# A change to a kernel

A Trainium2 kernel in raw Bass. Each change is traced through the code before it is run; then its result is given, and at the end why.

## The inputs

From the reference program:

~~~python
D_MODEL = 1024
BATCH = 1
SEQ = 1024
DEPTH = 1
CHUNK = 64
N_BRANCH = 3
BRANCH_WIDTH = D_MODEL // 2
POOL_WINDOWS = (2, 4, 8, 16)
N_POOL_GROUPS = len(POOL_WINDOWS)
POOL_GROUP = BRANCH_WIDTH // N_POOL_GROUPS
CONV_K = 3
SB_HEAD_DIM = 64
SB_HEADS = BRANCH_WIDTH // SB_HEAD_DIM
Q_BLOCK = 128
RMS_EPS = 1e-6
IN_SIZES = (BRANCH_WIDTH,) * 10 + (N_BRANCH * D_MODEL,)
N_IN = sum(IN_SIZES)
GRID_W = 64
CTX_LEN = 256
MLA_HEADS = 8
MLA_Q_RANK = 256
MLA_KV_RANK = 256
MLA_NOPE = 64
MLA_ROPE = 32
MLA_V = 64
MLA_SCALE = (MLA_NOPE + MLA_ROPE) ** -0.5
RET_HEADS = 4
RET_DK = 128
RET_DV = 128
RET_CHUNK = 128
D_FF = 2816
CONV_WIDTH = 3
ROPE_BASE = 10000.0
EPS = 1e-6
MLA_WIDTH = MLA_HEADS * MLA_V
RET_WIDTH = RET_HEADS * RET_DV
MIX_WIDTH = MLA_WIDTH + RET_WIDTH
IN_SIZES_2 = (MLA_Q_RANK, MLA_KV_RANK, MLA_ROPE, RET_HEADS * RET_DK, RET_HEADS * RET_DK, RET_WIDTH, RET_WIDTH)
IN_SPLITS = tuple(int(v) for v in np.cumsum(IN_SIZES_2)[:-1])
def setup_inputs(seed=0):
    out = dict(first_inputs(seed))
    for name, value in second_inputs(seed + 1).items():
        if name != "x":
            out[name + "_2"] = value
    return out
def setup_inputs(seed=0):
    import zlib
    import numpy as np
    out = dict(_drawn_inputs(seed))
    spreads = {}
    factors = {'conv_b': 8.0,
     'ctx_2': 3.283,
     'c_ctx_2': 2.7,
     'b_ada_2': 3.52,
     'g_norm1_2': 8.0,
     'g_q_2': 8.0,
     'w_uq_2': 5.086,
     'g_kv_2': 8.0,
     'g_ret_2': 8.0,
     'g_norm2_2': 8.0,
     'conv_b_2': 8.0,
     'g_final_2': 2.827}
    for name, (base, spread) in spreads.items():
        noise = np.random.default_rng([zlib.crc32(name.encode()), seed]).standard_normal(out[name].shape)
        drawn = base * np.exp(spread * noise) if base else spread * noise
        out[name] = __import__('jax').numpy.asarray(drawn.astype(out[name].dtype))
    for name, factor in factors.items():
        out[name] = (out[name] * factor).astype(out[name].dtype)
    return out
~~~

## The kernel

This version passes the check below. Parts that the changes do not touch are left out, as marked.

~~~python
from contextlib import ExitStack, contextmanager
import numpy as np
import concourse.bass as bass
from concourse import mybir
F32 = mybir.dt.float32
F32R = mybir.dt.float32r
ACT = mybir.ActivationFunctionType
ALU = mybir.AluOpType
AX = mybir.AxisListType
P = 128
S = 1024
CTX = 256
SC = S + CTX
# ... lines 14 to 16 left out
BT = W // P
NCH = S // 512
UNIT = 1024
EPS = 1e-6
POOL_WINDOWS = (2, 4, 8, 16)
HD = 64
PAIRS = BT
MLA_SCALE = 96.0 ** -0.5
RET_SCALE = 128.0 ** -0.5
RH = 4
NC = S // P
NCC = CTX // P
# ... lines 29 to 66 left out
def rope_tables():
# ... lines 68 to 75 left out
    half = []
# ... lines 77 to 81 left out
    mla = np.zeros((P, S))
# ... lines 83 to 85 left out
class At:
    def __init__(self, base, per=0, i=None):
        self.base, self.per, self.i = base, per, i
# ... lines 89 to 96 left out
    def half(self, extra=0):
        return self.base // 2 + extra if self.i is None else (self.per // 2) * self.i + (self.base // 2 + extra)
class Chain:
    def __init__(self, eng, sem):
        self.eng, self.sem, self.n, self.i, self.per, self.start = eng, sem, 0, None, 0, 0
    def value(self):
        return self.n if self.i is None else self.per * self.i + self.n
    def __call__(self, ins):
        self.n += 1
        ins.then_inc(self.sem, 1)
        self.eng.wait_ge(self.sem, self.value())
    @contextmanager
    def body(self, i, per, times):
        self.i, self.per, self.start = i, per, self.n
        yield
        assert self.n - self.start == per, f"{self.n - self.start} steps in a body of {per}"
        self.i, self.n = None, self.start + per * times
class Core:
    pass
STAGES = (
    ("sb", PAIRS, 4, 4),
    ("merge_sb", 2, 6, 8),
    ("pool", 2, 6, 6),
    ("merge_pool", 2, 6, 8),
    ("conv", BT, 4, 4),
    ("merge_conv", 2, 6, 8),
# ... lines 123 to 129 stand in the diff
    ("down", 1, 2, 8),
)
FIRST_UNIT, FIRST_TILE, _u, _t = {}, {}, 0, 2
for _name, _steps, _units, _tiles in STAGES:
    FIRST_UNIT[_name], FIRST_TILE[_name] = _u, _t
    _u, _t = _u + _steps * _units, _t + _steps * _tiles
NUNITS = _u
ADA = 4
ADA_STEP, _u = {}, 0
for _name, _steps, _, _ in STAGES:
    if _name in ("merge_sb", "pool", "merge_pool", "conv", "merge_conv"):
        ADA_STEP[_name] = _u
        _u += _steps
assert ADA * _u == 6 * DT
BLOCKS = [(qc, kb, a, max(0, kb - 4 * qc) * P)
# ... lines 145 to 150 stand in the diff
        with nc.sbuf_tensor(name, shape, dt) as t:
            return t
    with nc.sbuf_tensor(f"{name}_before", [P, int(kb * 256)], F32):
        with nc.sbuf_tensor(name, shape, dt) as t:
            pass
    return t
def lay_out(nc, ctx):
# ... lines 158 to 160 left out
    k.raw = place(nc, "weights_raw", 16, [P, 2, UNIT], F32)
# ... lines 162 to 170 left out
    k.idle = place(nc, "idle", 33.75, [P, 4], F32)
    B = 34
# ... lines 173 to 178 left out
    T = B + 96
# ... lines 180 to 209 left out
    k.py = place(nc, "pool_y", T2 + 24, [P, S], F32)
# ... lines 211 to 221 left out
    k.kpe = place(nc, "key_rotated", 148, [P, SC], F32)
# ... lines 223 to 231 left out
    k.kz = [[place(nc, f"ret_k_tokens_{d}_{p}", 148 + 10 * n + 5 * m, [P, NC + NCC, P], F32R)
             for m, p in enumerate(("hi", "lo"))] for n, d in enumerate(("fwd", "bwd"))]
    k.st = [[place(nc, f"ret_states_{d}_{p}", 148 + 10 * n + 5 * m, [P, NC, P], F32R)
             for m, p in enumerate(("hi", "lo"))] for n, d in enumerate(("fwd", "bwd"))]
    k.rvt = [place(nc, f"ret_v_tokens_{p}", 168 + 5 * m, [P, NC + NCC, P], F32R) for m, p in enumerate(("hi", "lo"))]
    k.rkf = [place(nc, f"ret_k_features_{p}", 178 + 4 * m, [P, S], F32R) for m, p in enumerate(("hi", "lo"))]
    k.rqf = [place(nc, f"ret_q_then_scores_{p}", 186 + 4 * m, [P, S], F32R) for m, p in enumerate(("hi", "lo"))]
    k.rxf = [place(nc, f"ret_q_decayed_{p}", 194 + 4 * m, [P, S], F32R) for m, p in enumerate(("hi", "lo"))]
    k.dec = place(nc, "ret_decays", 202, [P, 5, P], F32)
    k.zeta = place(nc, "ret_zeta", 204.5, [P, 4], F32)
    k.lg = place(nc, "log_gamma", 204.6875, [P, 4 * RH], F32)
    k.cqn = [place(nc, f"latent_q_{p}", 34 + 8 * m, [P, 2, S], F32R) for m, p in enumerate(("hi", "lo"))]
# ... lines 244 to 261 stand in the diff
    k.fg = place(nc, "ff_g", 170, [P, 2, S], F32)
    k.fs = place(nc, "ff_silu", 178, [P, S], F32)
    k.ps = ctx.enter_context(nc.psum_tensor("psum", [P, 8 * 512], F32))
    k.sems = {}
    def sem(name):
        if name not in k.sems:
            k.sems[name] = ctx.enter_context(nc.semaphore(name))
        return k.sems[name]
    k.sem = sem
    k.T, k.B = T, B
    k.x_ready = lambda eng, c: eng.wait_ge(sem(f"x_loaded{c // 512}"), 16)
    return k
def tile_bank(slot):
    return 1536 * slot
def one(t, i):
    return t[:, bass.ds(i, 1), :].rearrange("p a n -> p (a n)")
def f32(ap):
    return ap.bitcast(F32)
def three(pe, out, lhs, rhs, start, stop, loose=False, first=None):
    (lh, ll), (rh, rl) = lhs, rhs
    mm = pe.matmul(out, lh, rh, start=start, stop=False, skip_group_check=loose)
    if first is not None:
        mm.then_inc(first, 1)
    pe.matmul(out, lh, rl, start=False, stop=False, skip_group_check=loose)
    return pe.matmul(out, ll, rh, start=False, stop=stop, skip_group_check=loose)
def gemm_tile(k, pe, tile, unit, lhs, rhs, depth, width=S, new_unit=True, ready=None, by_chunk=False):
    if new_unit:
        pe.wait_ge(k.sem("weights_split"), unit.value(1))
    pe.wait_ge(k.sem(f"tile_read{tile.slot}"), tile.half(0))
    c0 = tile_bank(tile.slot)
    first = k.sem("unit_started") if new_unit else None
    chunks = [(c, min(512, width - c)) for c in range(0, width, 512)]
    if by_chunk:
        for n, (c, w) in enumerate(chunks):
            for i in range(depth):
                ready(i, n)
                mm = three(pe, k.ps[:, c0 + c:c0 + c + w], lhs(i), rhs(i, c, w), i == 0, i == depth - 1, first=first)
                first = None
        mm.then_inc(k.sem("tile_done"), 1)
        return
    for i in range(depth):
        if ready is not None:
            ready(i, 0)
        for c, w in chunks:
            (lh, ll), (rh, rl) = lhs(i), rhs(i, c, w)
            mm = pe.matmul(k.ps[:, c0 + c:c0 + c + w], lh, rh, start=i == 0, stop=False)
            if first is not None:
                mm.then_inc(first, 1)
                first = None
            pe.matmul(k.ps[:, c0 + c:c0 + c + w], lh, rl, start=False, stop=False)
        for c, w in chunks:
            (lh, ll), (rh, rl) = lhs(i), rhs(i, c, w)
            mm = pe.matmul(k.ps[:, c0 + c:c0 + c + w], ll, rh, start=False, stop=i == depth - 1)
    mm.then_inc(k.sem("tile_done"), 1)
def unit_block(k, slot, stride=P, base=0):
    return lambda i: (k.wh[:, slot, base + i * stride:base + i * stride + P],
                      k.wl[:, slot, base + i * stride:base + i * stride + P])
def act_of(h, l):
    return lambda i, c, w: (h[:, i, c:c + w], l[:, i, c:c + w])
def full_gemm(k, pe, tile, unit, **how):
    gemm_tile(k, pe, tile, unit, unit_block(k, unit.slot), act_of(k.hh, k.hl), DT, **how)
def ada_load(k, act, a, stage, i, j):
# ... lines 324 to 326 left out
    src = a.w_ada[n] if isinstance(n, int) else a.w_ada[bass.ds(n, 1)].rearrange("a p n -> (a p) n")
    act.dma_start(k.adaw[:, :], src).then_inc(k.sem("ada_loaded"), 16)
def ada_product(k, pe, stage, i, j):
# ... lines 330 to 333 left out
    for t in range(DT):
        mm = pe.matmul(k.ps[:, 3072 + 2 * j:3074 + 2 * j], k.adaw[:, P * t:P * t + P], k.scf[:, 2 * t:2 * t + 2],
                       start=t == 0, stop=t == DT - 1)
    mm.then_inc(k.sem("ada_used"), 1)
def ada_store(k, dve, stage, i):
    s = ADA_STEP[stage]
    dve.wait_ge(k.sem("ada_used"), ADA * i + (ADA * s + ADA + 1))
    dve.tensor_copy(k.mod[:, bass.ds(ADA * i + ADA * s, ADA), :],
                    k.ps[:, 3072:3072 + 2 * ADA].rearrange("p (t n) -> p t n", n=2)).then_inc(k.sem("ada_read"), 1)
def bank(k, tile, width=S, c=0):
    b = tile_bank(tile.slot) + c
    return k.ps[:, b:b + width]
def wait_tile(k, eng, tile):
    eng.wait_ge(k.sem("tile_done"), tile.value(-1))
def read_tile(k, ins, tile):
    return ins.then_inc(k.sem(f"tile_read{tile.slot}"), 1)
def at_stage(stage, what, i, j):
# ... lines 351 to 362 stand in the diff
    if last // 2 > first // 2:
        with sp.Fori(first // 2, last // 2) as r:
            for s in range(2):
                load(s, 2 * r + s, 2 * r + (s - 1))
    if last % 2 and last > first:
        load(0, last - 1, last - 2)
def split_unit(k, pool, s, loaded, ready, started):
    pool.wait_ge(k.sem(f"raw_loaded{s}"), loaded)
    if started is not None:
        pool.wait_ge(k.sem("unit_started"), started)
    pool.tensor_tensor(k.wh[:, s, :], k.raw[:, s, :], k.one32[:, 0:1].to_broadcast([P, UNIT]), ALU.mult
                       ).then_inc(k.sem("weights_hi"), 1)
    pool.wait_ge(k.sem("weights_hi"), ready)
    pool.tensor_tensor(k.wl[:, s, :], k.raw[:, s, :], f32(k.wh[:, s, :]), ALU.subtract
                       ).then_inc(k.sem("weights_split"), 1)
def split_weights(k, pool, first, last):
    if first % 2:
        split_unit(k, pool, 1, 16 * (first // 2) + 16, first + 1, first)
        first += 1
    with pool.Fori(first // 2, last // 2) as r:
        for s in range(2):
            split_unit(k, pool, s, 16 * r + 16, 2 * r + (s + 1), 2 * r + s)
    if last % 2:
        split_unit(k, pool, 0, 16 * (last // 2) + 16, last, last - 1)
# ... lines 387 to 396 left out
def square_scalar(k, act, n, src, c0, w, first, behind=0):
# ... lines 398 to 406 left out
    act.activation(dst, src, ACT.Square).then_inc(k.sem("square_done"), 1)
    n.q += 1
def square_add(k, eng, n, c0, w, first):
# ... lines 410 to 412 left out
    eng.wait_ge(k.sem("square_done"), n.q)
# ... lines 414 to 424 left out
def stat_root_scalar(k, act, n, chunks, features):
    for c0, w in chunks:
# ... lines 427 to 429 left out
        act.activation(k.root[:, :w], k.ps[:, 3072 + 512 * (n.c % 2):3072 + 512 * (n.c % 2) + w], ACT.Sqrt,
                       bias=EPS, scale=1.0 / features).then_inc(k.sem("stat_root"), 1)
# ... lines 432 to 457 left out
def apply_vector(k, dve, ap, src, gain, c0, w=512):
# ... lines 459 to 463 left out
def apply_scalar(k, act, ap, hi, bias=None, w=512):
# ... lines 465 to 469 left out
        act.activation(t, t, ACT.Identity, bias=bias).then_inc(k.sem("normed_biased"), 1)
        act.wait_ge(k.sem("normed_biased"), ap.biased)
    act.activation(hi, t, ACT.Copy).then_inc(k.sem("normed_hi"), 1)
def apply_low(k, pool, ap, hi, lo, w=512):
# ... lines 474 to 478 left out
def sb_tensor(k, pe):
    with pe.Fori(0, PAIRS) as i:
# ... lines 481 to 484 left out
        for t in range(NC):
            mm = pe.transpose(k.ps[:, 3072 + P * t:3072 + P * t + P], k.vy[:, P * t:P * t + P],
                              k.const[:, CONSTS["ident"]:CONSTS["ident"] + P])
        mm.then_inc(k.sem("sb_v_turned"), 1)
        for slot in range(2):
            last = at_stage("sb", "tile", i, 2 + slot)
            pe.wait_ge(k.sem(f"tile_read{last.slot}"), last.half(1))
        pe.wait_ge(k.sem("sb_v_split"), i + 1)
        for step in range(NB + LAG_OUT):
# ... lines 494 to 505 left out
            if 0 <= n < NB:
                qc, kb, a, off = BLOCKS[n]
                b = 3072 + 512 * a
                head = kb == 4 * qc + 3
# ... lines 510 to 537 left out
        def tile(j):
            t = at_stage("sb", "tile", i, j)
            wait_tile(k, act, t)
            return bank(k, t)
# ... lines 542 to 548 left out
        for step in range(NB + 6):
# ... lines 550 to 580 left out
    for step in range(2, NB + 6):
# ... lines 582 to 597 left out
        for j, (hi, lo, scale) in enumerate(((k.qh, k.ql, HD ** -0.5), (k.kh, k.kl, 1.0))):
# ... lines 599 to 605 left out
        for step in range(NB + LAG_OUT):
# ... lines 607 to 774 left out
        src, bufs, d = k.pv, [k.pa, k.pb], 1
# ... lines 776 to 886 left out
    for j, (first, v, g) in enumerate(((DT, 0, "g1"), (DT, 1, "g1"), (4 * DT, 0, "g2"))):
# ... lines 888 to 969 left out
    for j, width in enumerate(LATENTS):
        if j == 2:
            pe.wait_ge(k.sem("ctx_split"), 1)
        h2_gemm(k, pe, at_stage("latents", "tile", 0, j), at_stage("latents", "unit", 0, j), width,
                ready=None if j else ready, by_chunk=j == 0)
# ... lines 975 to 982 left out
        t = at_stage("latents", "tile", 0, j)
# ... lines 984 to 1020 left out
    t = at_stage("latents", "tile", 0, 4)
# ... lines 1022 to 1029 left out
RK, RV, RQ, RKT, RVT, RSC, RG, RDF, RDB, RO, RM, RVAR = range(12)
def ret_tensor(k, pe):
    ident = k.const[:, CONSTS["ident"]:CONSTS["ident"] + P]
# ... lines 1033 to 1037 left out
    with pe.Fori(0, RH) as i:
# ... lines 1039 to 1043 left out
        for j, width in ((RK, SC), (RV, SC), (RQ, S)):
            h2_gemm(k, pe, tile(j), at_stage("ret", "unit", i, j), width)
        for j, src, ready in ((RKT, k.rk, "ret_k_roped"), (RVT, k.rv, None)):
# ... lines 1047 to 1054 left out
            mm.then_inc(k.sem("tile_done"), 1)
# ... lines 1056 to 1059 left out
        mm.then_inc(k.sem("tile_done"), 1)
# ... lines 1061 to 1069 left out
            mm.then_inc(k.sem("tile_done"), 1)
# ... lines 1071 to 1081 left out
        mm.then_inc(k.sem("tile_done"), 1)
        for n, (j, pair) in enumerate(((RM, k.rxf), (RVAR, k.rkf))):
            b = begin(j)
            pe.wait_ge(k.sem("ret_stat_split"), 2 * i + (n + 1))
            for c in range(NCH):
                s = slice(512 * c, 512 * c + 512)
                pe.matmul(k.ps[:, b + 512 * c:b + 512 * c + 512], k.ones[:, :], pair[0][:, s], start=True, stop=False)
                mm = pe.matmul(k.ps[:, b + 512 * c:b + 512 * c + 512], k.ones[:, :], pair[1][:, s], start=False, stop=True)
            mm.then_inc(k.sem("tile_done"), 1)
def ret_scalar(k, act, a, ch):
# ... lines 1092 to 1096 left out
    with act.Fori(0, RH) as i, ch.body(i, 1, RH):
        tile = lambda j: at_stage("ret", "tile", i, j)
        lf, lb = k.lg[:, bass.ds(i, 1)], k.lg[:, bass.ds(i + RH, 1)]
        for src, dst, s in ((C("fwd"), k.dec[:, 0, :], lf), (C("bwd"), k.dec[:, 1, :], lb),
                            (C("xf"), k.dec[:, 3, :], lf), (C("xb"), k.dec[:, 4, :], lb),
                            (C("zf", 1), k.zeta[:, 0:1], lf), (C("zb", 1), k.zeta[:, 1:2], lb)):
# ... lines 1103 to 1114 left out
        for d in range(2):
            act.activation(k.kz[d][0][:, :, :], bank(k, tile(RKT), SC).rearrange("p (c n) -> p c n", n=P), ACT.Copy,
                           scale=k.zeta[:, 2 + d:3 + d]).then_inc(k.sem("ret_kz_hi"), 1)
# ... lines 1118 to 1137 left out
        read_tile(k, act.activation(k.rs[:, :, :], bank(k, tile(RVAR)).rearrange("p (c n) -> p c n", n=P), ACT.Sqrt,
                                    bias=EPS, scale=1.0 / P), tile(RVAR))
        act.wait_ge(k.sem("ret_out"), i + 1)
        act.dma_start(a.o_store[:, bass.ds(i + BT, 1), :].rearrange("p a n -> p (a n)"), k.rq[:, :]
                      ).then_inc(k.sem("ret_stored"), 16)
        act.wait_ge(k.sem("ret_stored"), 16 * i + 16)
        ch(act.activation(k.idle[:, 1:2], k.idle[:, 1:2], ACT.Copy))
def ret_vector(k, dve, ch):
# ... lines 1146 to 1149 left out
        ps = bank(k, t)
# ... lines 1151 to 1160 left out
    with dve.Fori(0, RH) as i, ch.body(i, PER, RH):
# ... lines 1162 to 1174 left out
        for d in range(2):
            dve.wait_ge(k.sem("ret_kz_hi"), 2 * i + 2)
            ins = dve.scalar_tensor_tensor(k.kz[d][1][:, :, :], kt, k.zeta[:, 2 + d:3 + d], f32(k.kz[d][0][:, :, :]),
# ... lines 1178 to 1191 left out
        dve.wait_ge(k.sem(f"tile_read{t.slot}"), t.half(1))
        for d, (j, x) in enumerate(((RDF, k.rxf), (RDB, k.rkf))):
# ... lines 1194 to 1198 left out
            dve.tensor_tensor(x[1][:, :], buf, f32(x[0][:, :]), ALU.subtract).then_inc(k.sem("ret_decayed_split"), 1)
# ... lines 1200 to 1202 left out
            order = list(range(NC)) if d == 0 else list(range(NC - 1, -1, -1))
# ... lines 1204 to 1207 left out
            for p, c in zip(order, order[1:]):
                ins = dve.scalar_tensor_tensor(k.rs[:, c, :], k.rs[:, p, :], g, inc(p), ALU.mult, ALU.add)
# ... lines 1210 to 1213 left out
            dve.wait_ge(k.sem(f"tile_read{t.slot}"), t.half(1))
# ... lines 1215 to 1219 left out
        dve.tensor_tensor(k.rxf[1][:, :], k.rq[:, :], f32(k.rxf[0][:, :]), ALU.subtract).then_inc(k.sem("ret_stat_split"), 1)
# ... lines 1221 to 1223 left out
        dve.wait_ge(k.sem(f"tile_read{t.slot}"), t.half(1))
        ch(dve.tensor_tensor(k.rv[:, 0:S], k.rt[:, :], k.rt[:, :], ALU.mult))
        dve.wait_ge(k.sem("ret_stat_hi"), 2 * i + 2)
        dve.tensor_tensor(k.rkf[1][:, :], k.rv[:, 0:S], f32(k.rkf[0][:, :]), ALU.subtract).then_inc(k.sem("ret_stat_split"), 1)
        t = tile(RVAR)
        dve.wait_ge(k.sem(f"tile_read{t.slot}"), t.half(1))
# ... lines 1230 to 1234 left out
        dve.wait_ge(k.sem("ret_stored"), 16 * i + 16)
def latents_back_sync(k, sp, a):
    t = at_stage("ret", "tile", RH - 1, RG)
    wait_tile(k, sp, t)
    sp.wait_ge(k.sem("latents_stored"), 48)
    for dst, src, name in ((k.cqr[:, :, :], a.cq_store, "cq"), (k.ckvr[:, :, :], a.ckv_store, "ckv"),
                           (k.kpr[64:96, :], a.kpe_store, "kpe")):
        sp.dma_start(dst, src).then_inc(k.sem(f"{name}_back"), 16)
# ... lines 1243 to 1249 stand in the diff
            pool.wait_ge(k.sem("latents_split"), n)
        one = k.one32[:, 0:1] if rows == P else k.one32[64:96, 0:1]
        pool.tensor_tensor(hi, src, one.to_broadcast([rows, w]), ALU.mult).then_inc(k.sem("latents_hi"), 1)
        pool.wait_ge(k.sem("latents_hi"), n + 1)
# ... lines 1254 to 1421 stand in the diff
        act.wait_ge(k.sem(f"o_back{i // 2 * 2}"), 16)
        act.activation(k.hh[:, i, :], k.outr[:, i, :], ACT.Copy).then_inc(k.sem("o_hi"), 1)
    for j in range(DT):
# ... lines 1425 to 1428 left out
    for c in range(NCH):
        for i in range(DT):
            apply_scalar(k, act, ap, k.hh[:, i, 512 * c:512 * c + 512], bias=k.mod[:, 3 * DT + i, 0:1])
def out2_vector(k, dve, n, ap):
    for m, i in enumerate(O_ORDER):
        dve.wait_ge(k.sem("o_hi"), m + 1)
        dve.tensor_tensor(k.hl[:, i, :], k.outr[:, i, :], f32(k.hh[:, i, :]), ALU.subtract).then_inc(k.sem("o_split"), 1)
    dve.wait_ge(k.sem("x1_back"), 16)
    for j in range(DT):
        t = at_stage("out2", "tile", 0, j)
        wait_tile(k, dve, t)
        dve.scalar_tensor_tensor(k.x[:, j, :], bank(k, t), k.mod[:, 2 * DT + j, 0:1], k.x[:, j, :],
                                 ALU.mult, ALU.add).then_inc(k.sem("x2_done"), 1)
# ... lines 1442 to 1458 left out
def up_tensor(k, pe, stage, i, ready=None):
# ... lines 1460 to 1467 left out
def up_scalar(k, act, stage, i, step):
    if stage == "ffn":
        act.wait_ge(k.sem("ff_split"), 2 * step)
# ... lines 1471 to 1516 left out
    up_tensor(k, pe, "up0", 0, ready)
# ... lines 1518 to 1525 left out
    split_scalar(k, act, 0, at_stage("up0", "tile", 0, 3))
# ... lines 1527 to 1542 left out
def end_vector(k, dve, n):
    for j in range(DT):
        t = at_stage("down", "tile", 0, j)
        wait_tile(k, dve, t)
        dve.scalar_tensor_tensor(k.x[:, j, :], bank(k, t), k.mod[:, 5 * DT + j, 0:1], k.x[:, j, :],
                                 ALU.mult, ALU.add).then_inc(k.sem("x3_done"), 1)
# ... lines 1549 to 1560 left out
def end_sync(k, sp, a):
    for c in range(NCH):
        s = slice(512 * c, 512 * c + 512)
        for h in range(2):
            sp.wait_ge(k.sem("finished"), DT * c + 4 * h + 4)
            sp.dma_start(a.out[:, 4 * h:4 * h + 4, s], k.outr[:, 4 * h:4 * h + 4, s]).then_inc(k.sem("out_stored"), 16)
    sp.wait_ge(k.sem("out_stored"), 16 * 2 * NCH)
class Arrays:
    pass
def two_blocks_program(nc, stream, w_ada, x, context, params, consts, ret_table, mla_table, out):
    a = Arrays()
    a.w_ada, a.x, a.ctx, a.ret_table, a.mla_table, a.out, a.params, a.consts = w_ada, x, context, ret_table, mla_table, out, params, consts
# ... lines 1573 to 1576 left out
    a.o_store = nc.dram_tensor("o_store", (P, DT, S), F32).ap()
    with ExitStack() as ctx:
        k = lay_out(nc, ctx)
# ... lines 1580 to 1589 stand in the diff
            n, ap = Norms(), Applies()
            pool.wait_ge(k.sem("one32"), 1)
            split_unit(k, pool, 0, 16, 1, None)
            low_parts(k, pool, ap, k.hh, k.hl)
            n.pass_over(2 * DT, 2)
            sb_gpsimd(k, pool)
# ... lines 1596 to 1604 stand in the diff
        def _(act):
            ch = Chain(act, k.sem("scalar_steps"))
            n, ap = Norms(), Applies()
# ... lines 1608 to 1624 left out
        def _(dve):
# ... lines 1626 to 1644 left out
        def _(pe):
# ... lines 1646 to 1671 left out
def weight_stream(i):
# ... lines 1673 to 1691 left out
    kpe = w2[:, 512:544]
# ... lines 1693 to 1732 left out
def kernel(**inputs):
# ... lines 1734 to 1736 left out
    ret_table, mla_table = rope_tables()
# ... lines 1738 to 1748 left out
~~~

## The check

Each version is built for the chip and then run in the instruction-level simulator with its race detector on. The run must end, and the outputs must be finite and agree with the reference within bounds. A version can fail by a data race, a semaphore race, a deadlock, NaN or inf, wrong values, a read of memory that it has not written, or a refusal by the build. The simulator fills memory that was never written with NaN and refuses most reads of bytes that still belong to an earlier tile. The race detector takes semaphore waits and drains, with what follows from them, as order. Queue order serves between TensorE's matmuls and transposes, except in the row-tile case below; on another engine it does not order a compute instruction's write after an earlier compute instruction's read, whatever the distance. It also counts as data races, when nothing orders them, two engines on one PSUM bank and 32-partition quadrant, reads included; two matmuls from different row tiles of one tiling mode into one bank and quadrant; and two Pool instructions in which different Q7 cores both read or both write the same 16 partitions, the cores being counted from each operand's start partition. A wait on an engine's compute instruction covers its earlier compute instructions. Most reads of SBUF or PSUM bytes last written under another tensor's name are refused, padding included.

## Change 1, to the kernel above

~~~diff
--- before.py
+++ after.py
@@ -123,7 +123,9 @@
     ("out1", 1, DT, DT),
     ("latents", 1, 5, 5),
     ("ret", RH, 4, 12),
-    ("mla", PAIRS, 2, 36),
+    ("mla_first", 1, 1, 3),
+    ("mla", PAIRS - 1, 2, 38),
+    ("mla_last", 1, 1, 35),
     ("out2", 1, DT, DT),
     ("up0", 1, 4, 4),
     ("ffn", FT // 2 - 1, 6, 12),
@@ -145,6 +147,7 @@
           for qc in range(NCH) for kb in range(4 * qc + 3, -1, -1) for a in range(2)]
 NB = len(BLOCKS)
 NLOGIT, NEX = 7, 3
+NPROBS = 3
 NORMED = 3
 def place(nc, name, kb, shape, dt):
     if kb == 0:
@@ -244,18 +247,20 @@
     k.ckvn = [place(nc, f"latent_kv_{p}", 50 + 10 * m, [P, 2, SC], F32R) for m, p in enumerate(("hi", "lo"))]
     k.cqr = place(nc, "latent_q_back", 70, [P, 2, S], F32)
     k.ckvr = place(nc, "latent_kv_back", 78, [P, 2, SC], F32)
-    k.mk = [place(nc, f"mla_k_{p}", 88 + 5 * m, [P, SC], F32R) for m, p in enumerate(("hi", "lo"))]
-    k.mq = [place(nc, f"mla_q_{p}", 98 + 4 * m, [P, S], F32R) for m, p in enumerate(("hi", "lo"))]
-    k.mv = [place(nc, f"mla_v_{p}", 106 + 5 * m, [P, NC + NCC, P], F32R) for m, p in enumerate(("hi", "lo"))]
-    k.mvr = place(nc, "mla_v_raw", 116, [P, SC], F32)
-    k.mqf = place(nc, "mla_q_f32", 121, [P, S], F32)
-    k.mqt = place(nc, "mla_q_part", 125, [P, S], F32)
-    k.mtab = place(nc, "mla_table", 129, [P, S], F32)
+    k.mk = [[place(nc, f"mla_k{s}_{p}", (88, 103)[s] + 5 * m, [P, SC], F32R) for m, p in enumerate(("hi", "lo"))]
+            for s in range(2)]
     k.kpr = place(nc, "key_rotated_back", 98, [P, SC], F32)
+    k.mq = [[place(nc, f"mla_q{s}_{p}", (70, 124)[s] + 4 * m, [P, S], F32R) for m, p in enumerate(("hi", "lo"))]
+            for s in range(2)]
+    k.mvr = place(nc, "mla_v_raw", 78, [P, SC], F32)
+    k.mqf = place(nc, "mla_q_f32", 83, [P, S], F32)
+    k.mqt = place(nc, "mla_q_part", 98, [P, S], F32)
+    k.mv = [place(nc, f"mla_v_{p}", 114 + 5 * m, [P, NC + NCC, P], F32R) for m, p in enumerate(("hi", "lo"))]
+    k.mtab = place(nc, "mla_table", 132, [P, S], F32)
     k.pt = [place(nc, f"probs_turned_{p}", 138 + 20 * m, [P, 2, NC + NCC, 2 * P], F32R) for m, p in enumerate(("hi", "lo"))]
-    k.probs = place(nc, "probs", 183, [P, 2, SC], F32)
-    k.mo = place(nc, "mla_out", 193, [P, S], F32)
-    k.stat = place(nc, "softmax_stats", 197, [P, 4, 16], F32)
+    k.probs = place(nc, "scores_then_probs", 183, [P, NPROBS, SC], F32)
+    k.mo = place(nc, "mla_out", 198, [P, S], F32)
+    k.stat = place(nc, "softmax_stats", 202, [P, 4, 16], F32)
     k.fh = place(nc, "ff_hi", B + 64, [P, 2, S], F32R)
     k.fl = place(nc, "ff_lo", B + 72, [P, 2, S], F32R)
     k.fa = place(nc, "ff_a", 162, [P, 2, S], F32)
@@ -351,12 +356,14 @@
     first = (FIRST_UNIT if what == "unit" else FIRST_TILE)[stage]
     per = next(s[2 if what == "unit" else 3] for s in STAGES if s[0] == stage)
     return At(first + per * i + j) if isinstance(i, int) else At(first + j, per, i)
+def load_unit(k, sp, s, src, split):
+    if split is not None:
+        sp.wait_ge(k.sem("weights_split"), split)
+    sp.dma_start(k.raw[:, s, :], src).then_inc(k.sem(f"raw_loaded{s}"), 16)
 def load_weights(k, sp, stream, first, last):
     def load(s, u, split):
-        if split is not None:
-            sp.wait_ge(k.sem("weights_split"), split)
         src = stream[u] if isinstance(u, int) else stream[bass.ds(u, 1)].rearrange("a p n -> (a p) n")
-        sp.dma_start(k.raw[:, s, :], src).then_inc(k.sem(f"raw_loaded{s}"), 16)
+        load_unit(k, sp, s, src, split)
     while first < last and (first < 2 or first % 2):
         load(first % 2, first, first - 1 if first >= 2 else None)
         first += 1
@@ -1243,7 +1250,7 @@
 def latents_back_gpsimd(k, pool):
     pieces = [(k.cqr[:, j, :], [m[:, j, :] for m in k.cqn], "cq", S, P) for j in range(2)]
     pieces += [(k.ckvr[:, j, :], [m[:, j, :] for m in k.ckvn], "ckv", SC, P) for j in range(2)]
-    pieces += [(k.kpr[64:96, :], [m[64:96, :] for m in k.mk], "kpe", SC, 32)]
+    pieces += [(k.kpr[64:96, :], [m[64:96, :] for m in mk], "kpe", SC, 32) for mk in k.mk]
     for n, (src, (hi, lo), name, w, rows) in enumerate(pieces):
         pool.wait_ge(k.sem(f"{name}_back"), 16)
         if rows != P:
@@ -1254,168 +1261,226 @@
         pool.tensor_tensor(lo, src, f32(hi), ALU.subtract).then_inc(k.sem("latents_split"), 1)
     pool.wait_ge(k.sem("latents_split"), len(pieces))
 QB = S // P
-HEAD_ORDER = [("S", 0)]
-for _q in range(1, QB + 1):
-    HEAD_ORDER += ([("S", _q)] if _q < QB else []) + [("T", _q - 1)]
-    if _q % 2 == 1 and _q > 1:
-        HEAD_ORDER += [("O", _q // 2 - 1)]
-HEAD_ORDER += [("O", QB // 2 - 1)]
-_tile = {}
-for _what in HEAD_ORDER:
-    if _what[0] != "O":
-        _tile[_what] = 2 + len(_tile)
-HEAD_TILES = 2 + len(_tile)
+def pair_order(more):
+    order = []
+    for g in range(2 * QB + 2):
+        if g < 2 * QB:
+            order.append(("S", g))
+        if g >= 2:
+            order.append(("T", g - 2))
+        if g >= 4 and g % 2 == 0:
+            order.append(("O", (g - 4) // 2))
+        what = {3: "Q", 4: "K", 6: "V"}.get(g % QB) if g < 2 * QB else None
+        if what and (g < QB or more):
+            order.append((what, 1 if g < QB else 0))
+    return order + [("O", QB - 1)]
+def pair_tiles(order):
+    tiles = [w for w in order if w[0] != "O"]
+    return {w: n for n, w in enumerate(tiles)}
+FIRST_ORDER = [("Q", 0), ("K", 0), ("V", 0)]
+MLA_STAGES = (("mla_first", FIRST_ORDER), ("mla", pair_order(True)), ("mla_last", pair_order(False)))
+def mla_pairs(eng, step):
+    (first, o0), (mid, o1), (last, o2) = MLA_STAGES
+    step(first, o0, 0, -1)
+    with eng.Fori(0, PAIRS - 1) as i:
+        step(mid, o1, i, i)
+    step(last, o2, 0, PAIRS - 1)
+def head_count(pair, what, head):
+    return 1 if isinstance(pair, int) and pair < 0 else 2 * pair + (2 if head else 3)
 def mla_tensor(k, pe):
     ident = k.const[:, CONSTS["ident"]:CONSTS["ident"] + P]
-    pe.wait_ge(k.sem("latents_split"), 5)
-    with pe.Fori(0, PAIRS) as i:
-        for a in range(2):
-            tile = lambda j: at_stage("mla", "tile", i, HEAD_TILES * a + j)
-            for j, (x, width) in enumerate(((k.cqn, S), (k.ckvn, SC))):
-                u = at_stage("mla", "unit", i, a)
-                gemm_tile(k, pe, tile(j), u, unit_block(k, u.slot, base=2 * P * j), act_of(*x), 2, width,
-                          new_unit=j == 0)
-            t = tile(1)
-            pe.wait_ge(k.sem(f"tile_read{t.slot}"), t.half(1))
-            t = tile(0)
-            pe.wait_ge(k.sem(f"tile_read{t.slot}"), t.half(1))
-            for what, q in HEAD_ORDER:
-                if what == "S":
-                    t = tile(_tile[what, q])
-                    pe.wait_ge(k.sem(f"tile_read{t.slot}"), t.half(0))
-                    b = tile_bank(t.slot)
-                    for c in range(0, SC, 512):
-                        w = min(512, SC - c)
-                        mm = three(pe, k.ps[:, b + c:b + c + w],
-                                   (k.mq[0][0:96, P * q:P * q + P], k.mq[1][0:96, P * q:P * q + P]),
-                                   (k.mk[0][0:96, c:c + w], k.mk[1][0:96, c:c + w]), True, True)
-                    mm.then_inc(k.sem("tile_done"), 1)
-                    if q == 0:
-                        for c in range(NC + NCC):
-                            mm = pe.transpose(k.ps[:, 3072 + HD * c:3072 + HD * c + HD],
-                                              k.mvr[64:128, P * c:P * c + P], ident[64:128, 64:128])
-                        mm.then_inc(k.sem("mla_v_turned"), 1)
-                elif what == "T":
-                    t = tile(_tile[what, q])
-                    pe.wait_ge(k.sem(f"tile_read{t.slot}"), t.half(0))
-                    pe.wait_ge(k.sem("mla_probs"), 16 * i + (8 * a + q + 1))
-                    b = tile_bank(t.slot)
-                    for c in range(NC + NCC):
-                        mm = pe.transpose(k.ps[:, b + P * c:b + P * c + P], k.probs[:, q % 2, P * c:P * c + P], ident)
-                    mm.then_inc(k.sem("tile_done"), 1)
-                else:
-                    t = tile(_tile["T", 2 * q + 1])
-                    pe.wait_ge(k.sem(f"tile_read{t.slot}"), t.half(1))
-                    if q == 0:
-                        pe.wait_ge(k.sem("mla_v_split"), 2 * i + (a + 1))
-                    elif q >= 2:
-                        pe.wait_ge(k.sem("mla_out_read"), 8 * i + (4 * a + q - 1))
-                    b = 3072 + 512 * (q % 2)
-                    for c in range(NC + NCC):
-                        mm = three(pe, k.ps[:, b:b + 2 * P], (k.mv[0][:, c, :], k.mv[1][:, c, :]),
-                                   (k.pt[0][:, q % 2, c, :], k.pt[1][:, q % 2, c, :]), c == 0, c == NC + NCC - 1)
-                    mm.then_inc(k.sem("mla_out"), 1)
-            pe.wait_ge(k.sem("mla_out_read"), 8 * i + 4 * a + 4)
+    pe.wait_ge(k.sem("latents_split"), 6)
+    def step(stage, order, i, pair):
+        index = pair_tiles(order)
+        for what, g in order:
+            if what != "O":
+                t = at_stage(stage, "tile", i, index[what, g])
+                b = tile_bank(t.slot)
+            if what in "QK":
+                u = at_stage(stage, "unit", i, 0 if stage != "mla" or g else 1)
+                x, width = (k.cqn, S) if what == "Q" else (k.ckvn, SC)
+                gemm_tile(k, pe, t, u, unit_block(k, u.slot, base=0 if what == "Q" else 2 * P), act_of(*x), 2, width,
+                          new_unit=what == "Q")
+                continue
+            if what != "O":
+                pe.wait_ge(k.sem(f"tile_read{t.slot}"), t.half(0))
+            if what == "V":
+                pe.wait_ge(k.sem("mla_v_raw"), head_count(pair, what, g))
+                for c in range(NC + NCC):
+                    mm = pe.transpose(k.ps[:, b + HD * c:b + HD * c + HD], k.mvr[64:128, P * c:P * c + P],
+                                      ident[64:128, 64:128])
+                mm.then_inc(k.sem("tile_done"), 1)
+                continue
+            a, q = (g // QB, g % QB) if what != "O" else (g // (QB // 2), g % (QB // 2))
+            if what == "S":
+                if q == 0:
+                    pe.wait_ge(k.sem("mla_q_split"), 2 * pair + (a + 1))
+                    pe.wait_ge(k.sem("mla_k_split"), 2 * pair + (a + 1))
+                for c in range(0, SC, 512):
+                    w = min(512, SC - c)
+                    mm = three(pe, k.ps[:, b + c:b + c + w],
+                               (k.mq[a][0][0:96, P * q:P * q + P], k.mq[a][1][0:96, P * q:P * q + P]),
+                               (k.mk[a][0][0:96, c:c + w], k.mk[a][1][0:96, c:c + w]), True, True)
+                mm.then_inc(k.sem("tile_done"), 1)
+            elif what == "T":
+                pe.wait_ge(k.sem("mla_probs"), 16 * pair + (g + 1))
+                for c in range(NC + NCC):
+                    mm = pe.transpose(k.ps[:, b + P * c:b + P * c + P], k.probs[:, g % NPROBS, P * c:P * c + P], ident)
+                mm.then_inc(k.sem("tile_done"), 1)
+            else:
+                pe.wait_ge(k.sem("mla_probs_split"), 16 * pair + (2 * g + 2))
+                pe.wait_ge(k.sem("mla_out_read"), 8 * pair + (g + 1))
+                if q == 0:
+                    pe.wait_ge(k.sem("mla_v_split"), 2 * pair + (a + 1))
+                b = 3072 + 512 * (g % 2)
+                v = slice(HD * a, HD * a + HD)
+                for c in range(NC + NCC):
+                    mm = three(pe, k.ps[0:HD, b:b + 2 * P], (k.mv[0][:, c, v], k.mv[1][:, c, v]),
+                               (k.pt[0][:, g % 2, c, :], k.pt[1][:, g % 2, c, :]), c == 0, c == NC + NCC - 1)
+                mm.then_inc(k.sem("mla_out"), 1)
+    mla_pairs(pe, step)
+def turned(k, m, g):
+    return k.pt[m][:, (g // 2) % 2, :, P * (g % 2):P * (g % 2) + P]
 def mla_scalar(k, act, a):
     act.dma_start(k.mtab[:, :], a.mla_table).then_inc(k.sem("mtab_back"), 16)
-    act.wait_ge(k.sem("mla_v_cleared"), 2)
-    with act.Fori(0, PAIRS) as i:
-        for h in range(2):
-            tile = lambda j: at_stage("mla", "tile", i, HEAD_TILES * h + j)
-            wait_tile(k, act, tile(0))
-            act.activation(k.mqf[0:64, :], bank(k, tile(0))[0:64, :], ACT.Copy).then_inc(k.sem("mla_q_nope"), 1)
-            wait_tile(k, act, tile(1))
-            act.activation(k.mk[0][0:64, :], bank(k, tile(1), SC)[0:64, :], ACT.Copy).then_inc(k.sem("mla_k_hi"), 1)
-            act.activation(k.mvr[64:128, :], bank(k, tile(1), SC)[64:128, :], ACT.Copy).then_inc(k.sem("mla_v_raw"), 1)
-            act.wait_ge(k.sem("mla_q_roped"), 2 * i + (h + 1))
-            act.activation(k.mq[0][0:96, :], k.mqf[0:96, :], ACT.Copy).then_inc(k.sem("mla_q_hi"), 1)
-            act.wait_ge(k.sem("mla_v_turned"), 2 * i + (h + 1))
-            act.activation(k.mv[0][:, :, HD * h:HD * h + HD],
-                           k.ps[:, 3072:3072 + 10 * HD].rearrange("p (c n) -> p c n", n=HD), ACT.Copy
-                           ).then_inc(k.sem("mla_v_hi"), 1)
-            for what, q in HEAD_ORDER:
-                n = 8 * h + q
-                if what == "S":
-                    t = tile(_tile[what, q])
-                    act.wait_ge(k.sem("mla_max"), 16 * i + (n + 1))
-                    read_tile(k, act.activation(k.probs[:, q % 2, :], bank(k, t, SC), ACT.Exp, scale=MLA_SCALE,
-                                                bias=k.stat[:, 1, n:n + 1], accum_out=k.stat[:, 2, n:n + 1]), t)
-                elif what == "T":
-                    t = tile(_tile[what, q])
-                    wait_tile(k, act, t)
-                    if q >= 4 and q % 2 == 0:
-                        act.wait_ge(k.sem("mla_out"), 8 * i + (4 * h + (q // 2 - 1)))
-                    act.activation(k.pt[0][:, (q // 2) % 2, :, P * (q % 2):P * (q % 2) + P],
-                                   bank(k, t, SC).rearrange("p (c n) -> p c n", n=P), ACT.Copy
-                                   ).then_inc(k.sem("mla_probs_hi"), 1)
-        act.wait_ge(k.sem("mla_out_read"), 8 * i + 8)
-        act.dma_start(a.o_store[:, bass.ds(i, 1), :].rearrange("p a n -> p (a n)"), k.mo[:, :]
-                      ).then_inc(k.sem("mla_stored"), 16)
+    def step(stage, order, i, pair):
+        index = pair_tiles(order)
+        for what, g in order:
+            if what == "O":
+                continue
+            t = at_stage(stage, "tile", i, index[what, g])
+            if what == "Q":
+                wait_tile(k, act, t)
+                act.activation(k.mqf[0:64, :], bank(k, t)[0:64, :], ACT.Copy).then_inc(k.sem("mla_q_nope"), 1)
+            elif what == "K":
+                act.wait_ge(k.sem("mla_q_roped"), head_count(pair, what, g))
+                act.activation(k.mq[g][0][0:96, :], k.mqf[0:96, :], ACT.Copy).then_inc(k.sem("mla_q_hi"), 1)
+                wait_tile(k, act, t)
+                act.activation(k.mvr[64:128, :], bank(k, t, SC)[64:128, :], ACT.Copy).then_inc(k.sem("mla_v_raw"), 1)
+                act.activation(k.mk[g][0][0:64, :], bank(k, t, SC)[0:64, :], ACT.Copy).then_inc(k.sem("mla_k_hi"), 1)
+            elif what == "V":
+                wait_tile(k, act, t)
+                act.activation(k.mv[0][:, :, HD * g:HD * g + HD],
+                               bank(k, t, 10 * HD).rearrange("p (c n) -> p c n", n=HD), ACT.Copy
+                               ).then_inc(k.sem("mla_v_hi"), 1)
+            elif what == "S":
+                if g >= NPROBS:
+                    wait_tile(k, act, at_stage(stage, "tile", i, index["T", g - NPROBS]))
+                wait_tile(k, act, t)
+                read_tile(k, act.activation(k.probs[:, g % NPROBS, :], bank(k, t, SC), ACT.Copy), t)
+                if g < 2:
+                    mla_exp(k, act, pair, g)
+            else:
+                wait_tile(k, act, t)
+                if g >= 4 and g % 2 == 0:
+                    act.wait_ge(k.sem("mla_out"), 8 * pair + (g // 2 - 1))
+                act.activation(turned(k, 0, g), bank(k, t, SC).rearrange("p (c n) -> p c n", n=P), ACT.Copy
+                               ).then_inc(k.sem("mla_probs_hi"), 1)
+                if g + 2 < 2 * QB:
+                    mla_exp(k, act, pair, g + 2)
+    mla_pairs(act, step)
+def mla_exp(k, act, pair, g):
+    p = k.probs[:, g % NPROBS, :]
+    act.wait_ge(k.sem("mla_max"), 16 * pair + (g + 1))
+    act.activation(p, p, ACT.Exp, scale=MLA_SCALE, bias=k.stat[:, 1, g:g + 1], accum_out=k.stat[:, 2, g:g + 1]
+                   ).then_inc(k.sem("mla_exp"), 1)
 def mla_vector(k, dve, ch):
-    for m in k.mv:
-        dve.memset(f32(m[:, :, :]), 0.0).then_inc(k.sem("mla_v_cleared"), 1)
+    dve.memset(k.idle[:, 0:1], 0.0).then_inc(k.sem("mla_out_read"), 2)
+    dve.memset(k.idle[:, 1:2], 0.0).then_inc(k.sem("mla_stored"), 1)
     dve.wait_ge(k.sem("mtab_back"), 16)
-    with dve.Fori(0, PAIRS) as i, ch.body(i, 2 + 32, PAIRS):
-        for h in range(2):
-            tile = lambda j: at_stage("mla", "tile", i, HEAD_TILES * h + j)
-            t = tile(0)
-            wait_tile(k, dve, t)
-            dve.wait_ge(k.sem("mla_q_nope"), 2 * i + (h + 1))
-            dve.tensor_tensor(k.mqf[64:96, :], k.mtab[64:96, :], bank(k, t)[64:96, :], ALU.mult
-                              ).then_inc(k.sem("mla_q_cos"), 1)
-            read_q = dve.tensor_tensor(k.mqt[64:96, :], k.mtab[96:128, :], bank(k, t)[96:128, :], ALU.mult)
-            ch(read_q)
-            dve.wait_ge(k.sem("mla_q_cos"), 2 * i + (h + 1))
-            dve.tensor_tensor(k.mqf[64:96, :], k.mqf[64:96, :], k.mqt[64:96, :], ALU.add).then_inc(k.sem("mla_q_roped"), 1)
-            dve.wait_ge(k.sem("mla_q_roped"), 2 * i + (h + 1))
-            t1 = tile(1)
-            dve.wait_ge(k.sem("mla_v_raw"), 2 * i + (h + 1))
-            read_tile(k, dve.tensor_tensor(k.mk[1][0:64, :], bank(k, t1, SC)[0:64, :], f32(k.mk[0][0:64, :]),
-                                           ALU.subtract), t1)
-            dve.wait_ge(k.sem("mla_q_hi"), 2 * i + (h + 1))
-            read_tile(k, dve.tensor_tensor(k.mq[1][0:96, :], k.mqf[0:96, :], f32(k.mq[0][0:96, :]), ALU.subtract), t)
-            dve.wait_ge(k.sem("mla_v_hi"), 2 * i + (h + 1))
-            dve.tensor_tensor(k.mv[1][:, :, HD * h:HD * h + HD],
-                              k.ps[:, 3072:3072 + 10 * HD].rearrange("p (c n) -> p c n", n=HD),
-                              f32(k.mv[0][:, :, HD * h:HD * h + HD]), ALU.subtract).then_inc(k.sem("mla_v_split"), 1)
-            def normalise(q):
-                n = 8 * h + q
-                t = tile(_tile["S", q])
+    def step(stage, order, i, pair):
+        index = pair_tiles(order)
+        def normalise(g):
+            p = k.probs[:, g % NPROBS, :]
+            dve.wait_ge(k.sem("mla_exp"), 16 * pair + (g + 1))
+            dve.reciprocal(k.stat[:, 3, g:g + 1], k.stat[:, 2, g:g + 1]).then_inc(k.sem("mla_share"), 1)
+            dve.wait_ge(k.sem("mla_share"), 16 * pair + (g + 1))
+            dve.tensor_scalar(p, p, k.stat[:, 3, g:g + 1], None, ALU.mult).then_inc(k.sem("mla_probs"), 1)
+        def out(m):
+            dve.wait_ge(k.sem("mla_out"), 8 * pair + (m + 1))
+            if m == 0:
+                dve.wait_ge(k.sem("mla_stored"), 16 * pair + 1)
+            r = slice(HD * (m // 4), HD * (m // 4) + HD)
+            b, q = 3072 + 512 * (m % 2), m % 4
+            dve.tensor_copy(k.mo[r, 2 * P * q:2 * P * q + 2 * P], k.ps[0:HD, b:b + 2 * P]
+                            ).then_inc(k.sem("mla_out_read"), 1)
+        due = None
+        for what, g in order:
+            if what == "O":
+                if g == QB - 1:
+                    if due is not None:
+                        out(due)
+                    out(g)
+                else:
+                    due = g
+                continue
+            t = at_stage(stage, "tile", i, index[what, g])
+            heads = head_count(pair, what, g)
+            if what == "Q":
+                wait_tile(k, dve, t)
+                dve.wait_ge(k.sem("mla_q_nope"), heads)
+                if not (isinstance(pair, int) and pair < 0):
+                    dve.wait_ge(k.sem("mla_q_split"), heads - 1)
+                dve.tensor_tensor(k.mqf[64:96, :], k.mtab[64:96, :], bank(k, t)[64:96, :], ALU.mult
+                                  ).then_inc(k.sem("mla_q_cos"), 1)
+                read_tile(k, dve.tensor_tensor(k.mqt[64:96, :], k.mtab[96:128, :], bank(k, t)[96:128, :], ALU.mult), t)
+                dve.wait_ge(k.sem("mla_q_cos"), heads)
                 dve.wait_ge(k.sem(f"tile_read{t.slot}"), t.half(1))
-                ch(dve.reciprocal(k.stat[:, 3, n:n + 1], k.stat[:, 2, n:n + 1]))
-                dve.tensor_scalar(k.probs[:, q % 2, :], k.probs[:, q % 2, :], k.stat[:, 3, n:n + 1], None, ALU.mult
-                                  ).then_inc(k.sem("mla_probs"), 1)
-            for what, q in HEAD_ORDER:
-                n = 8 * h + q
-                if what == "S":
-                    t = tile(_tile[what, q])
-                    wait_tile(k, dve, t)
-                    ch(dve.tensor_reduce(k.stat[:, 0, n:n + 1], bank(k, t, SC), AX.X, ALU.max))
-                    dve.tensor_scalar(k.stat[:, 1, n:n + 1], k.stat[:, 0, n:n + 1], -MLA_SCALE, None, ALU.mult
-                                      ).then_inc(k.sem("mla_max"), 1)
-                elif what == "T":
-                    t2 = tile(_tile[what, q])
-                    dve.wait_ge(k.sem("mla_probs_hi"), 16 * i + (n + 1))
-                    ins = dve.tensor_tensor(k.pt[1][:, (q // 2) % 2, :, P * (q % 2):P * (q % 2) + P],
-                                            bank(k, t2, SC).rearrange("p (c n) -> p c n", n=P),
-                                            f32(k.pt[0][:, (q // 2) % 2, :, P * (q % 2):P * (q % 2) + P]), ALU.subtract)
-                    read_tile(k, ins, t2)
-                    if q == QB - 2:
-                        normalise(QB - 1)
-                else:
-                    dve.wait_ge(k.sem("mla_out"), 8 * i + (4 * h + q + 1))
-                    b = 3072 + 512 * (q % 2)
-                    r = slice(HD * h, HD * h + HD)
-                    dve.tensor_copy(k.mo[r, 2 * P * q:2 * P * q + 2 * P], k.ps[r, b:b + 2 * P]
-                                    ).then_inc(k.sem("mla_out_read"), 1)
-                if what == "S" and q:
-                    normalise(q - 1)
-        dve.wait_ge(k.sem("mla_stored"), 16 * i + 16)
+                dve.tensor_tensor(k.mqf[64:96, :], k.mqf[64:96, :], k.mqt[64:96, :], ALU.add
+                                  ).then_inc(k.sem("mla_q_roped"), 1)
+            elif what == "K":
+                dve.wait_ge(k.sem("mla_q_hi"), heads)
+                dve.tensor_tensor(k.mq[g][1][0:96, :], k.mqf[0:96, :], f32(k.mq[g][0][0:96, :]), ALU.subtract
+                                  ).then_inc(k.sem("mla_q_split"), 1)
+                dve.wait_ge(k.sem("mla_k_hi"), heads)
+                dve.tensor_tensor(k.mk[g][1][0:64, :], bank(k, t, SC)[0:64, :], f32(k.mk[g][0][0:64, :]),
+                                  ALU.subtract).then_inc(k.sem("mla_k_split"), 1)
+                dve.wait_ge(k.sem("mla_k_split"), heads)
+                read_tile(k, dve.memset(k.idle[:, 0:1], 0.0), t)
+            elif what == "V":
+                v = slice(HD * g, HD * g + HD)
+                dve.wait_ge(k.sem("mla_v_hi"), heads)
+                dve.tensor_tensor(k.mv[1][:, :, v], bank(k, t, 10 * HD).rearrange("p (c n) -> p c n", n=HD),
+                                  f32(k.mv[0][:, :, v]), ALU.subtract).then_inc(k.sem("mla_v_split"), 1)
+                dve.wait_ge(k.sem("mla_v_split"), heads)
+                read_tile(k, dve.memset(k.idle[:, 0:1], 0.0), t)
+            elif what == "S":
+                if g:
+                    normalise(g - 1)
+                if due is not None:
+                    out(due)
+                    due = None
+                dve.wait_ge(k.sem(f"tile_read{t.slot}"), t.half(1))
+                dve.tensor_reduce(k.stat[:, 0, g:g + 1], k.probs[:, g % NPROBS, :], AX.X, ALU.max
+                                  ).then_inc(k.sem("mla_max_raw"), 1)
+                dve.wait_ge(k.sem("mla_max_raw"), 16 * pair + (g + 1))
+                dve.tensor_scalar(k.stat[:, 1, g:g + 1], k.stat[:, 0, g:g + 1], -MLA_SCALE, None, ALU.mult
+                                  ).then_inc(k.sem("mla_max"), 1)
+            else:
+                if g == 2 * QB - 2:
+                    normalise(2 * QB - 1)
+                dve.wait_ge(k.sem("mla_probs_hi"), 16 * pair + (g + 1))
+                dve.tensor_tensor(turned(k, 1, g), bank(k, t, SC).rearrange("p (c n) -> p c n", n=P),
+                                  f32(turned(k, 0, g)), ALU.subtract).then_inc(k.sem("mla_probs_split"), 1)
+                dve.wait_ge(k.sem("mla_probs_split"), 16 * pair + (g + 1))
+                read_tile(k, dve.memset(k.idle[:, 0:1], 0.0), t)
+    mla_pairs(dve, step)
+def mla_sync(k, sp, stream, a):
+    first = FIRST_UNIT["mla_first"] + 3
+    with sp.Fori(0, PAIRS) as i:
+        for n in range(2):
+            load_unit(k, sp, (first + n) % 2, stream[bass.ds(2 * i + (first + n), 1)].rearrange("a p n -> (a p) n"),
+                      2 * i + (first + n - 1))
+        sp.wait_ge(k.sem("mla_out_read"), 8 * i + 10)
+        sp.dma_start(a.o_store[:, bass.ds(i, 1), :].rearrange("p a n -> p (a n)"), k.mo[:, :]
+                     ).then_inc(k.sem("mla_stored"), 16)
+    return first + 2 * PAIRS
 O_ORDER = list(range(BT, DT)) + list(range(BT))
 def out2_scalar(k, act, a, n, ap):
+    act.wait_ge(k.sem("mla_out_read"), 8 * PAIRS + 2)
     for g in (BT, BT + 2, 0, 2):
         if g == 0:
-            act.wait_ge(k.sem("mla_stored"), 16 * PAIRS)
+            act.wait_ge(k.sem("mla_stored"), 16 * PAIRS + 1)
         act.dma_start(k.outr[:, g:g + 2, :], a.o_store[:, g:g + 2, :]).then_inc(k.sem(f"o_back{g}"), 16)
     act.dma_start(k.x[:, :, :], a.x1_store).then_inc(k.sem("x1_back"), 16)
     for i in O_ORDER:
@@ -1580,10 +1645,10 @@
         block = ctx.enter_context(nc.Block())
         @block.sync
         def _(sp):
-            mla = FIRST_UNIT["mla"]
+            mla = FIRST_UNIT["mla_first"]
             load_weights(k, sp, stream, 0, mla + 3)
             latents_back_sync(k, sp, a)
-            load_weights(k, sp, stream, mla + 3, NUNITS)
+            load_weights(k, sp, stream, mla_sync(k, sp, stream, a), NUNITS)
             end_sync(k, sp, a)
         @block.gpsimd
         def _(pool):
@@ -1596,9 +1661,9 @@
             split_weights(k, pool, FIRST_UNIT["merge_sb"] + 1, FIRST_UNIT["latents"] + 1)
             n.pass_over(2 * DT, 2)
             enter_gpsimd(k, pool, n, ap)
-            split_weights(k, pool, FIRST_UNIT["latents"] + 1, FIRST_UNIT["mla"] + 1)
+            split_weights(k, pool, FIRST_UNIT["latents"] + 1, FIRST_UNIT["mla_first"] + 1)
             latents_back_gpsimd(k, pool)
-            split_weights(k, pool, FIRST_UNIT["mla"] + 1, FIRST_UNIT["up0"] + 1)
+            split_weights(k, pool, FIRST_UNIT["mla_first"] + 1, FIRST_UNIT["up0"] + 1)
             low_parts(k, pool, ap, k.hh, k.hl)
             split_weights(k, pool, FIRST_UNIT["up0"] + 1, NUNITS)
         @block.scalar
~~~

### Trace

1. Hunks in order.
- STAGES: "mla" becomes mla_first (1 unit, 3 tiles), mla (3 trips of 2 units, 38 tiles), mla_last (1 unit, 35 tiles).
- NPROBS = 3.
- Layout: two `mk`, two `mq`; `mvr`, `mqf`, `mqt`, `mv`, `mtab`, `mo`, `stat` moved; `probs` stays at 183 and grows to NPROBS slots.
- `load_unit` is split out of `load_weights`.
- `latents_back_gpsimd`: six pieces, kpe written into both `mk`.
- MLA order and all engine bodies rewritten: V gets its own tile, O writes PSUM partitions 0:64 of banks 6 and 7, scores are copied to `probs` before Exp. The vector body starts with two memsets of `k.idle`, which seed `mla_out_read` and `mla_stored`.
- `mla_sync`: sync loads units and stores `mo`.
- `out2_scalar`: new waits; the blocks use the new stage names.

2. Counts. `pair_order(True)` has 16 S, 16 T, and Q, K, V twice: 38. `pair_order(False)` has 35, and the first order 3. 3 + 3*38 + 35 = 152 = 4*38; units 1 + 6 + 1 = 8. Unit choice `0 if stage != "mla" or g else 1` puts head 1 on unit 0 and the next pair's head 0 on unit 1, the order in which PE meets them. This agrees.

3. Weights. For u = 2i + first + n the load waits `weights_split` at u-1, so unit u-2 has left that raw slot. At i=0 with M = FIRST_UNIT["mla_first"], the second load (M+4) needs unit M+2 split, which needs unit M+1 started: Q1 of pair 0, at g=3. The `mo` store comes after, so sync holds nothing up. The function returns M+11, where loading resumes. Closed.

4. Layout in KiB: mq0 70-78, mvr 78-83, mqf 83-87, mk0 88-98, mqt 98-102 over kpr 98-103, mk1 103-113, mv 114-124, mq1 124-132, mtab 132-136, pt 138-178, probs 183-198, mo 198-202, stat 202. Can mq0, mvr or mqt hit a latent still being split? `pe.wait_ge(k.sem("latents_split"), 6)` precedes the first Q tile, and the writers wait for that tile. Pool's early writes at 103-113 meet whatever ret keeps there; those placements are left out, so no finding is drawn.

5. Score chain. Act S0 copies to probs 0 and signals tile_read; vector reduces and makes mla_max 1; act does exp 0. S1: vector normalises 0 (needs mla_exp 1), then max 1. S2, T0: act exp 2 follows T0's copy. S3 on act waits for T0's tile before reusing probs 0. Middle, g=8: `normalise(7)` needs exp 7, issued in T5, ahead of S8. End: exp 15 is in T13, `normalise(15)` is in vector's T14 before PE's T15. The next pair's S0 reuses probs 0 after T15 (15%3=0), whose tile act has already awaited. No cycle.

6. O chain. `mla_out_read` starts at 2. O_m waits 8*pair+m+1, meaning outs through m-2 are read, the last user of bank 6+m%2. Vector's out(m) runs at the next S; out 6 and out 7 run after T15, and O7 needs only outs 0 to 5. Sync stores at 8i+10, all eight read. `mla_stored` at 16*pair+1 holds the next pair's first write to `mo`.

7. PSUM sharing. Q: vector waits mla_q_nope. K: vector waits mla_k_hi, which covers act's earlier mvr read. V and T: vector waits the hi copy. S: act alone reads the bank. The Trainium skill's PSUM page counts two engines on one bank and quadrant as a collision even for reads; each pair here is ordered. The copy from ps[0:64] to mo[64:128] has a single input, so the skill's two-input quadrant hazard does not arise.

8. Reuse of `mqf`. Act's Q copy has no direct wait on the last head's `mq` low part. PE's Q tile waits tile_read counts that include vector's later T reads, and those follow the K subtract. Vector's own write waits mla_q_split at heads-1. Closed. `mv` loses its clear, but O reads only columns `v`, both parts written before mla_v_split.

9. Seeds. New lines: `dve.memset(k.idle[:, 0:1], 0.0).then_inc(k.sem("mla_out_read"), 2)` and `dve.memset(k.idle[:, 1:2], 0.0).then_inc(k.sem("mla_stored"), 1)`. Who else touches `k.idle[:, 1:2]`? Act, in every ret trip: `ch(act.activation(k.idle[:, 1:2], k.idle[:, 1:2], ACT.Copy))`, both read and write.

Last ret trip, i=3. Act waits ret_stored at 64, then runs that activation, waiting for it on scalar_steps, its own chain. Vector's last printed line of the trip is `dve.wait_ge(k.sem("ret_stored"), 16 * i + 16)`, also 64. Then mla_vector begins with the memsets.

Both accesses are released by the same event, the landing of the o_store DMA. The DMA precedes both and orders neither against the other. Does a later wait help? `dve.wait_ge(k.sem("mtab_back"), 16)` would, because act issues the mtab DMA after its chain wait; but it stands after the memsets. In the other direction, act's activation waits for nothing that vector does after ret_stored. The old body cleared `mv` in that place, which act was not using.

The bytes are the same 4 per partition on all 128 partitions, so this is a write against a read and a write on two engines. The lines between ret_vector and mla_vector in the vector block are left out; no printed line supplies an order.

10. Other risk in step 9: the increment of 2 on a compute instruction. The Trainium skill's overview says compute semaphores go by 1. Whether the builder refuses 2 is not shown, so it stays a minor doubt. The 1 added to `mla_stored` precedes any DMA on it through the mla_out_read chain, so its waits at 1 and 17 each have one way to be met.

11. Column 0's memsets later in the stage each follow a wait on a vector instruction issued after the previous memset, so vector's own writes are ordered.

12. Weighing. The pipeline, banks and counts hold. The unordered access to `k.idle[:, 1:2]` between act's last ret step and vector's second seed stands on every schedule, as no wait separates them. The detector should report a data race there, at the start of MLA; a build refusal of the increment is the lesser possibility.

Verdict before the run: it fails with a data race (chance of passing: 14 in 100).

### Result

The version failed with a data race.

~~~text
RaceCondition: Single-core race (core 0)
WRITE(idle) without proper synchronization with prior op WRITE(idle) which is Activation instruction #873, but this WRITE is only synchronized with Activation instructions through #871.
Prior Instruction I-1795 : ACT Activation wait:S[ret_stored]>=R[Activation_tmp_1792] out=[dt.float32@idle_set+1:[[4, 128], [1, 1]]] in=[dt.float32@idle_set+1:[[4, 128], [1, 1]], 0, 1, 0] func=ActivationFunctionType.Copy  update:S[scalar_steps]++1
Current Instruction I-3939 : DVE Memset out=[dt.float32@idle_set+1:[[4, 128], [1, 1]]] mode=Const constant=0  update:S[mla_stored]++1
~~~

## Trying a fix

Step 9 found this: I-3939 is vector's `mla_stored` seed on `k.idle[:, 1:2]`; I-1795, Activation #873, is ret's last chain write there, beyond covered #871. The seed must follow that write; `mtab_back` already carries that order, so moving one line below its wait suffices.

~~~diff
--- before.py
+++ after.py
@@ -1387,6 +1387,6 @@
 def mla_vector(k, dve, ch):
     dve.memset(k.idle[:, 0:1], 0.0).then_inc(k.sem("mla_out_read"), 2)
+    dve.wait_ge(k.sem("mtab_back"), 16)
     dve.memset(k.idle[:, 1:2], 0.0).then_inc(k.sem("mla_stored"), 1)
-    dve.wait_ge(k.sem("mtab_back"), 16)
     def step(stage, order, i, pair):
         index = pair_tiles(order)
~~~

Act issues the mtab DMA only after its chain wait has counted the ret activation, so the wait at 16 orders the seed after it. No count changes, and vector itself is the first to wait for `mla_stored`, much later, so no cycle arises. The build accepted the increment of 2. The remaining risk is a hidden second fault: the moved buffers, above all Pool's early write at 103 to 113 KiB, meet placements that are left out. Chance of passing: 77 in 100.

The patched version passed the check.

The pass confirms that the existing wait on `mtab_back` orders the seed after act's last ret step, and that the moved buffers trip nothing in this check; it was not run on a chip. The patch cures the race without a new wait. It gives up only the seed's chance to run ahead of the table load. The column 0 seed stays above that wait, where no printed line of another engine touches its bytes.

## Why change 1 failed

The deciding rule is the check's: semaphore waits and what follows from them are order; timing is not. Two engines released by one DMA's landing are each behind that DMA and still unordered with each other.

Before the change this race was absent: vector cleared `mv` at this point, and no printed vector line wrote column 1 of `idle`.

On a chip the two writes really are unordered, but the printed lines use `idle` only to carry increments, and column 1 feeds only itself. No output is harmed as far as the printed code goes; this was not run on a chip.

The trace in hindsight. Step 9 decided it, and the message names the pair that it named. Step 8's reason is wrong for pair 0's second Q tile: the earlier tiles in its slot since the MLA stage began are K0, S0, S2 and S3, with no T tile among them. The order holds all the same, because the `tile_read` count that PE awaits there includes K0's read, which vector signals after the subtract that writes `mq`'s low part. Steps 4 and 9 rested partly on left-out lines: ret's placements at 103-113 KiB, and the code between the two vector functions. The message settles the second. The patched version's pass settles the first for this check, since Pool's early writes stand there unchanged. Step 10's doubt about a builder refusal of the increment of 2 is settled too, since the failing version was built and run, and the patched version keeps that increment. The skill's overview says compute semaphores go by 1, which the check did not enforce; no chip run shows more.

To carry over. When a seed or dummy instruction is added to carry an increment, check who last touched its scratch bytes on another engine, and whether a wait that covers that access, directly or through something ordered after it, precedes the write. A DMA that was issued before the access and that both engines await does not do this; a DMA that the other engine issues after it has waited for the access does.
